# A change to a kernel

A Trainium2 kernel in Tile. Each change is traced through the code before it is run; then its result is given, and at the end why.

## The inputs

From the reference program:

~~~python
D_MODEL = 1024
BATCH = 1
SEQ = 2048
DEPTH = 1
HEAD_DIM = 64
MIX_WIDTH = D_MODEL
FOX_HEADS = (MIX_WIDTH // 2) // HEAD_DIM
SWA_Q_HEADS = (MIX_WIDTH // 2) // HEAD_DIM
SWA_KV_HEADS = 2
SWA_GROUP = SWA_Q_HEADS // SWA_KV_HEADS
WINDOW = 128
Q_BLOCK = 128
ROPE_THETA = 10000.0
RMS_EPS = 1e-6
FOX_W = FOX_HEADS * HEAD_DIM
SWA_W = SWA_Q_HEADS * HEAD_DIM
SWA_KV_W = SWA_KV_HEADS * HEAD_DIM
IN_SIZES = (FOX_W, FOX_W, FOX_W, FOX_HEADS, FOX_W, SWA_W, SWA_KV_W, SWA_KV_W, SWA_W)
IN_WIDTH = FOX_W * 4 + FOX_HEADS + SWA_W * 2 + SWA_KV_W * 2
kernel_name = "hybrid_fox_swa_sink_parallel_heads"
_drawn_inputs = setup_inputs
def setup_inputs(seed: int = 0) -> dict:
    key = jax.random.key(seed)
    ks = jax.random.split(key, 12)
    x = jax.random.normal(ks[0], (BATCH, SEQ, D_MODEL), jnp.float32)
    c = jax.random.normal(ks[1], (BATCH, D_MODEL), jnp.float32)
    positions = jnp.broadcast_to(jnp.arange(SEQ, dtype=jnp.int32)[None, :], (BATCH, SEQ))
    w_ada = jax.random.normal(ks[2], (DEPTH, D_MODEL, 3 * D_MODEL), jnp.float32) * (0.5 * D_MODEL ** -0.5)
    b_ada = jax.random.normal(ks[3], (DEPTH, 3 * D_MODEL), jnp.float32) * 0.02
    g_pre = 1.0 + 0.1 * jax.random.normal(ks[4], (DEPTH, D_MODEL), jnp.float32)
    w_in = jax.random.normal(ks[5], (DEPTH, D_MODEL, IN_WIDTH), jnp.float32) * D_MODEL ** -0.5
    b_fgate = jax.random.uniform(ks[6], (DEPTH, FOX_HEADS), jnp.float32, 1.0, 4.0)
    sinks = jax.random.normal(ks[7], (DEPTH, SWA_Q_HEADS), jnp.float32)
    w_out = jax.random.normal(ks[8], (DEPTH, MIX_WIDTH, D_MODEL), jnp.float32) * MIX_WIDTH ** -0.5
    g_post = 1.0 + 0.1 * jax.random.normal(ks[9], (DEPTH, D_MODEL), jnp.float32)
    return {"x": x, "c": c, "positions": positions, "w_ada": w_ada, "b_ada": b_ada,
            "g_pre": g_pre, "w_in": w_in, "b_fgate": b_fgate, "sinks": sinks,
            "w_out": w_out, "g_post": g_post}
def setup_inputs(seed=0):
    import zlib
    import numpy as np
    out = dict(_drawn_inputs(seed))
    spreads = {}
    factors = {'sinks': 8.0}
    for name, (base, spread) in spreads.items():
        noise = np.random.default_rng([zlib.crc32(name.encode()), seed]).standard_normal(out[name].shape)
        drawn = base * np.exp(spread * noise) if base else spread * noise
        out[name] = __import__('jax').numpy.asarray(drawn.astype(out[name].dtype))
    for name, factor in factors.items():
        out[name] = (out[name] * factor).astype(out[name].dtype)
    return out
~~~

## The kernel

This version passes the check below. Parts that the changes do not touch are left out, as marked.

~~~python
import math
from contextlib import ExitStack
import concourse.bass as bass
import concourse.tile as tile
from concourse import mybir
from concourse.bass_isa import ReduceOp
from concourse.masks import make_identity
from concourse._compat import with_exitstack
F32 = mybir.dt.float32
F32R = mybir.dt.float32r
F16 = mybir.dt.float16
BF16 = mybir.dt.bfloat16
I32 = mybir.dt.int32
AF = mybir.ActivationFunctionType
ALU = mybir.AluOpType
AX = mybir.AxisListType
P = 128
S = 2048
D = 1024
KT = D // P
NB = S // P
CH = 512
NCH = S // CH
HALF = 1024
EPS = 1e-6
PS_SCALE = 2.0 ** -25
NEG = -1.0e30
VB = P + 8
LIFT = 10.0 * math.log(2.0)
LIFT_A = 3.0 * math.log(2.0)
XA, XB, XC = 2.0 ** 15, 2.0 ** 6, 2.0 ** -5
XM, XR, VW = 66, 69, 129
TWO_PI = 2.0 * math.pi
OFF_QA, OFF_KA, OFF_VA, OFF_FA, OFF_ZA = 0, 512, 1024, 1536, 1544
OFF_QB, OFF_KB, OFF_VB, OFF_ZB = 2056, 2568, 2696, 2824
# ... lines 36 to 52 left out
):
    nc = tc.nc
    V, A, G, PE, SP = nc.vector, nc.scalar, nc.gpsimd, nc.tensor, nc.sync
    xs, os_ = x[0], out[0]
    w_ada0, w_in0, w_out0 = w_ada[0], w_in[0], w_out[0]
    DRAM = bass.MemoryType.DRAM
    PSUM = bass.MemoryType.PSUM
    dram = ctx.enter_context(tc.tile_pool(name="dram", bufs=1, space=DRAM))
    bkx = ExitStack()
    ps_bk = bkx.enter_context(tc.tile_pool(name="ps_bk", bufs=1, space=PSUM, reuse_waits="tile"))
    psx = ExitStack()
    ps_x = psx.enter_context(tc.tile_pool(name="ps_x", bufs=5, space=PSUM, reuse_waits="tile"))
    const = ctx.enter_context(tc.tile_pool(name="const", bufs=1))
    small = ctx.enter_context(tc.tile_pool(name="small", bufs=4))
    o_d = [dram.tile([CH, D], F32, name=f"o_d{t}") for t in range(NCH)]
    z_d = dram.tile([KT, P, S], F32, name="z_d")
    cs_d = dram.tile([32, S], F32, name="cs_d")
    sn_d = dram.tile([2, 32, S], F32, name="sn_d")
    mx_d = [dram.tile([P, 1], F32, name=f"mx_d{n}") for n in range(3)]
    gg_d = dram.tile([P, D], F32, name="gg_d")
    def sm(n, tag):
        return small.tile([P, n], F32, tag=tag, name=tag)
    def pow2_floor(dst, src, bits_tag):
        t = sm(1, bits_tag)
        V.tensor_scalar(t[:], src, 1.0e-30, None, op0=ALU.max)
        V.tensor_scalar(dst.bitcast(I32), t[:].bitcast(I32), 0x7F800000, None, op0=ALU.bitwise_and)
    def rsqrt_mean(dst, ss, n):
        v = sm(n, "rs_v")
        V.tensor_scalar(v[:], ss, 1.0 / D, EPS, op0=ALU.mult, op1=ALU.add)
        y = sm(n, "rs_y")
        h = small.tile([P, n], I32, tag="rs_h", name="rs_h")
        V.tensor_scalar(h[:], v[:].bitcast(I32), 1, None, op0=ALU.logical_shift_right)
        V.tensor_scalar(y[:].bitcast(I32), h[:], -1, 0x5F3759DF, op0=ALU.mult, op1=ALU.add)
        for it in range(3):
            t = sm(n, "rs_t")
            V.tensor_tensor(t[:], y[:], y[:], op=ALU.mult)
            V.tensor_tensor(t[:], t[:], v[:], op=ALU.mult)
            V.tensor_scalar(t[:], t[:], -0.5, 1.5, op0=ALU.mult, op1=ALU.add)
            y2 = dst if it == 2 else sm(n, "rs_y")
            V.tensor_tensor(y2[:], y[:], t[:], op=ALU.mult)
            y = y2
    right = ExitStack()
    hpool = right.enter_context(tc.tile_pool(name="hpool", bufs=1, side="right"))
    wpool = right.enter_context(tc.tile_pool(name="wpool", bufs=2, side="right"))
    wpq = right.enter_context(tc.tile_pool(name="wpq", bufs=1, side="right"))
    mxp = right.enter_context(tc.tile_pool(name="mxp", bufs=3, side="right"))
    early = ExitStack()
    def early_pool(name, bufs):
        return early.enter_context(tc.tile_pool(name=name, bufs=bufs, side="right", reuse_waits="tile"))
    xin, hst, vbw = early_pool("xin", 5), early_pool("hst", 3), early_pool("vbw", 1)
    swx = ExitStack()
    swc = swx.enter_context(tc.tile_pool(name="swc", bufs=1))
    hT = [hpool.tile([P, 2, KT, CH], F16, name=f"hT{i}") for i in range(NCH)]
    cosT = swc.tile([P, S], F32, name="cosT")
    sinT = swc.tile([P, S], F32, name="sinT")
    pH = const.tile([P, 1], F32, name="pH")
    Gp = const.tile([P, KT], F32, name="Gp")
    Shp = const.tile([P, KT], F32, name="Shp")
    ident = const.tile([P, P], F32, name="ident")
    identb = const.tile([P, P], BF16, name="identb")
    identh = const.tile([P, P], F16, name="identh")
    dmaskT = const.tile([P, P], BF16, name="dmaskT")
    lift = const.tile([P, 1], F32, name="lift")
    pfl = const.tile([P, 1], F32, name="pfl")
    csum = const.tile([P, 8, NB], F32, name="csum")
    dmask = const.tile([P, P], BF16, name="dmask")
    triu = const.tile([P, P], F32, name="triu")
    ones = const.tile([P, P], F32, name="ones")
    sil = const.tile([P, KT], F32, name="sil")
    kf = const.tile([P, 1], F32, name="kf")
    bmask = const.tile([P, 2 * P], F32, name="bmask")
    bfg = const.tile([P, 8], F32, name="bfg")
    snk = const.tile([P, 8], F32, name="snk")
    def kappa(pw, name):
        kap = const.tile([P, 1], F32, name=f"kap_{name}")
        V.tensor_scalar(kap[:], pw[:], pH[:], 0.125, op0=ALU.mult, op1=ALU.mult)
        return kap
    bk = [ps_bk.tile([P, CH], F32, name=f"bk{n}") for n in range(3)]
    held, order_ = set(), [0, 1, 2]
    def bank(hold=False):
        n = next(n for n in order_ if n not in held)
        order_.remove(n)
        order_.append(n)
        if hold:
            held.add(n)
        return n
    def release(n):
        held.discard(n)
        order_.remove(n)
        order_.append(n)
    late = []
    def after(n, f):
        late.append([n, f])
    def tick():
        now = [f for n, f in late if n <= 1]
        late[:] = [[n - 1, f] for n, f in late if n > 1]
        for f in now:
            f()
    wq = {}
    kaps_seen = []
    def w_load(key, pieces):
        width = VB if key == "vb" else P
        raw = (vbw if key == "vb" else wpool).tile([P, KT, width], F32, tag="wraw", name=f"wr_{key}")
        o = 0
        for col0, n in pieces:
            G.dma_start(raw[:, :, o:o + n], w_in0[:, col0:col0 + n].rearrange("(k p) n -> p k n", p=P))
            o += n
        wq[key] = [raw]
    def w_max(key):
        mx = sm(1, "w_mx")
        V.tensor_reduce(mx[:], wq[key][0][:], axis=AX.XY, op=ALU.max, apply_absolute_value=True)
        md = mx_d[len(kaps_seen) % 3]
        kaps_seen.append(key)
        G.dma_start(md[:], mx[:])
        wq[key].append(md)
    def w_back(key):
        mxr = mxp.tile([P, P], F32, tag="mxr", name="mxr")
        G.dma_start(mxr[:], wq[key].pop().rearrange("p o -> (p o)").partition_broadcast(P))
        wq[key].append(mxr)
    def w_split(key, floor):
        raw, mxr = wq[key]
# ... lines 174 to 184 left out
        whl = pool.tile([P, 2, KT, width], F16, tag="whl", name=f"wh_{key}")
# ... lines 186 to 189 left out
    scl, isc, czs, facs, kaps = {}, {}, {}, {}, {}
    def col(name):
        return const.tile([P, 1], F32, name=name)
# ... lines 193 to 214 left out
    def pieces(key):
        kind, j = key[:2], int(key[2:] or 0)
        if kind == "vb":
            return [(OFF_VB, P), (OFF_FA, 8)]
        if kind == "qk":
            return [(OFF_QA + j * 64, 64), (OFF_KA + j * 64, 64)]
        return [({"qb": OFF_QB, "kb": OFF_KB, "va": OFF_VA, "za": OFF_ZA, "zb": OFF_ZB}[kind] + j * P, P)]
    def proj_units(key, ci, evac):
        st_ = {}
        def unit(k):
            if k == 0:
                st_[0] = bank(True)
            whl, ps = wq[key], bk[st_[0]][:]
            for n, (a, b) in enumerate(((0, 0), (0, 1), (1, 0))):
                PE.matmul(ps, whl[:, a, k, :], hT[ci][:, b, k, :],
                          start=(k == 0 and n == 0), stop=(k == KT - 1 and n == 2))
            if k == KT - 1:
                evac(ps, lambda: release(st_[0]))
        return [lambda k=k: unit(k) for k in range(KT)]
    def value_units(key, ci, dst):
        st_ = {}
        def unit(n_):
            if n_ == 0:
                st_[0] = bank(True)
# ... lines 239 to 248 left out
                def low():
                    for h in range(2):
                        V.scalar_tensor_tensor(lo[:, :, h], pv4[:, :, h], PS_SCALE, hi[:, :, h],
                                               op0=ALU.mult, op1=ALU.subtract)
                    release(st_[0])
                after(2, low)
        return [lambda n=n: unit(n) for n in range(8)]
    def evac_z(kt, key, ci):
        def evac(ps, free):
            t = op_.tile([P, CH], F32, tag="tz", name="tz")
            def mul():
                V.scalar_tensor_tensor(t[:], t[:], 1.0, ps, op0=ALU.add, op1=ALU.mult)
                free()
                G.dma_start(z_d[kt, :, ci * CH:(ci + 1) * CH], t[:])
            after(1, lambda: A.activation(t[:], ps, AF.Tanh, scale=czs[key][:]))
            after(2, mul)
        return evac
    xt, rstd = {}, {}
    def load_x(t):
        xt[t] = xin.tile([P, D], F32, tag="xt", name=f"xt{t}")
        SP.dma_start(xt[t][:], xs[t * P:(t + 1) * P, :])
    def squares(ci):
        rstd[ci] = sm(4, "ss"), sm(4, "rst")
        for u in range(4):
            junk = hst.tile([P, D], BF16, tag="junk", name="junk", bufs=1)
            A.activation(junk[:], xt[ci * 4 + u][:], AF.Square, accum_out=rstd[ci][0][:, u:u + 1])
    def normal(ci):
        ss, rst = rstd.pop(ci)
        rsqrt_mean(rst, ss[:], 4)
        for u in range(4):
            t = ci * 4 + u
            V.tensor_scalar(xt[t][:], xt[t][:], rst[:, u:u + 1], None, op0=ALU.mult)
    def turn_x(ci, k):
        px = ps_x.tile([P, CH], F32, tag="x", name="px")
        for u in range(4):
            PE.transpose(px[:, u * P:(u + 1) * P], xt[ci * 4 + u][:, k * P:(k + 1) * P], ident[:])
        hf = hst.tile([P, CH], F32, tag="hf", name="hf")
        def split():
            V.tensor_copy(hT[ci][:, 0, k, :], hf[:])
            V.tensor_tensor(hT[ci][:, 1, k, :], hf[:], hT[ci][:, 0, k, :], op=ALU.subtract)
        after(1, lambda: A.activation(hf[:], px[:], AF.Identity, scale=Gp[:, k:k + 1], bias=Shp[:, k:k + 1]))
        after(2, split)
    start = ExitStack()
    st = start.enter_context(tc.tile_pool(name="start", bufs=1, reuse_waits="tile"))
    wad = start.enter_context(tc.tile_pool(name="wad", bufs=8, reuse_waits="tile"))
    with tc.manual_schedule():
        rows = st.tile([P, P], F32, name="rows")
        posi = st.tile([P, CH], I32, name="posi")
        ifr = st.tile([P, 1], F32, name="ifr")
# ... lines 298 to 304 left out
        def load_ada(half, k):
            wa[half, k] = wad.tile([P, D], F32, tag="wa", name=f"wa{half}{k}")
            SP.dma_start(wa[half, k][:], w_ada0[k * P:(k + 1) * P, half * D:(half + 1) * D])
# ... lines 308 to 322 left out
        cols = st.tile([P, 40], F32, name="cols")
        V.tensor_copy(cols[:], bk[0][:, :40])
        th = st.tile([P, KT], F32, name="th")
        A.activation(th[:], cols[:, 0:8], AF.Tanh, scale=0.5)
        hc = st.tile([P, KT], F32, name="hc")
# ... lines 328 to 338 left out
        zero = st.tile([P, 2 * P], F32, name="zero")
        V.memset(zero[:], 0.0)
        bm1 = st.tile([P, 2 * P], F32, name="bm1")
        G.affine_select(bm1[:], zero[:], [[-1, 2 * P]], ALU.is_ge, NEG, base=P, channel_multiplier=1)
        G.affine_select(bmask[:], bm1[:], [[1, 2 * P]], ALU.is_ge, NEG, base=-1, channel_multiplier=-1)
        dm32 = st.tile([P, P], F32, name="dm32")
        G.affine_select(dm32[:], zero[:, :P], [[-1, P]], ALU.is_ge, NEG, base=0, channel_multiplier=1)
        dm32t = st.tile([P, P], F32, name="dm32t")
        G.affine_select(dm32t[:], zero[:, :P], [[1, P]], ALU.is_ge, NEG, base=0, channel_multiplier=-1)
        G.affine_select(triu[:], ones[:], [[1, P]], ALU.is_ge, 0.0, base=0, channel_multiplier=-1)
        ang = st.tile([P, CH], F32, name="ang")
        kh = st.tile([P, CH], F32, name="kh")
        kl = st.tile([P, CH], F32, name="kl")
        V.tensor_copy(ang[:], posi[:])
        V.tensor_scalar(ang[:], ang[:], ifr[:], None, op0=ALU.mult)
        MAGIC = 1.5 * 2.0 ** 23
# ... lines 355 to 360 left out
        for _ in range(3):
# ... lines 362 to 369 left out
        PI_IN = 3.1415925
        V.tensor_scalar(ang[:], ang[:], PI_IN, -PI_IN, op0=ALU.min, op1=ALU.max)
        sp_ = st.tile([P, CH], F32, name="sp_")
        sn_ = st.tile([P, CH], F32, name="sn_")
        cs_ = st.tile([P, CH], F32, name="cs_")
# ... lines 375 to 389 left out
        acc = st.tile([P, D], F32, name="acc")
# ... lines 391 to 404 left out
        def col8(name):
            return st.tile([P, KT], F32, name=name)
# ... lines 407 to 418 left out
        bmx = st.tile([P, 1], F32, name="bmx")
        V.tensor_reduce(bmx[:], bnd[:], axis=AX.X, op=ALU.max)
        PE.transpose(bk[0][0:1, 0:P], bmx[:], ident[:])
        bm = st.tile([1, 1], F32, name="bm")
# ... lines 423 to 425 left out
        ipH = st.tile([P, 1], F32, name="ipH")
# ... lines 427 to 444 left out
    def open_fox():
        early.close()
        fxv = right.enter_context(tc.tile_pool(name="fxv", bufs=1, side="right", reuse_waits="tile"))
        vt = fx["vt"] = fxv.tile([P, NB, 8, VW], F16, name="vt")
        lk = fx["lk"] = fxv.tile([P, NB, XR], F16, name="lk")
        fx["lq"] = [fxv.tile([P, 4, XR], F16, name=f"lq{n}") for n in range(2)]
# ... lines 451 to 457 left out
    def va_units(j, ci):
        rows_ = slice(4 * ci, 4 * ci + 4)
        heads = slice(2 * j, 2 * j + 2)
        return value_units(f"va{j}", ci, lambda: (fx["vt"][:, rows_, heads, 0:64], fx["vt"][:, rows_, heads, 65:VW]))
    swa = ExitStack()
    def swa_pool(name, bufs, **kw):
        return swa.enter_context(tc.tile_pool(name=name, bufs=bufs, reuse_waits="tile", **kw))
    op_ = swa_pool("op", 3)
    onp = swa_pool("onp", 4)
    stp = swa_pool("stp", 2)
# ... lines 468 to 473 left out
    fl = fap.tile([P, NB, 8], F32, name="fl")
    kst = [kvp.tile([P, 2, S], F16, name=f"kst{g}") for g in range(2)]
    vb = kvp.tile([P, NB, 2, P], F16, name="vb")
    def evac_rope(ci, finish, pool):
        cols_ = slice(ci * CH, (ci + 1) * CH)
        def evac(ps, free):
            qf = swt.tile([P, CH], F32, tag="qf", name="qf")
            qs = swt.tile([P, CH], F32, tag="qs", name="qs")
            qc = op_.tile([P, CH], F32, tag="tz", name="qc")
            stg = pool.tile([P, 2, CH], F16, tag="st", name="stb")
            def copy():
                A.activation(qf[:], ps, AF.Copy, scale=PS_SCALE)
                for r in range(4):
                    SP.dma_start(qs[32 * r:32 * r + 32, :], qf[32 * (r ^ 1):32 * (r ^ 1) + 32, :])
            def cos():
                V.scalar_tensor_tensor(qc[:], ps, PS_SCALE, cosT[:, cols_], op0=ALU.mult, op1=ALU.mult)
                free()
            def low():
                V.tensor_tensor(stg[:, 1, :], qc[:], stg[:, 0, :], op=ALU.subtract)
                finish(stg)
            after(1, copy)
            after(2, cos)
            after(5, lambda: G.tensor_tensor(qs[:], qs[:], sinT[:, cols_], op=ALU.mult))
            after(6, lambda: V.tensor_tensor(qc[:], qc[:], qs[:], op=ALU.add))
            after(7, lambda: A.activation(stg[:, 0, :], qc[:], AF.Copy))
            after(8, low)
        return evac
    def kb_units(ci):
        cols_ = slice(ci * CH, (ci + 1) * CH)
        def finish(stg):
            for g in range(2):
                for h in range(2):
                    SP.dma_start(kst[g][64 * h:64 * h + 64, :, cols_], stg[64 * g:64 * g + 64, :, :])
        return proj_units("kb", ci, evac_rope(ci, finish, stp))
    def vb_units(ci):
        st_ = {}
        def unit(n_):
            u = n_ // 2
            if n_ % 4 == 0:
# ... lines 513 to 522 left out
                def high():
                    for h in range(2):
                        A.activation(vb[:, t0:t0 + 2, h, 0:64], ps2[:, :, 64 * h:64 * h + 64], AF.Copy, scale=PS_SCALE)
                def low():
                    for h in range(2):
                        V.scalar_tensor_tensor(vb[:, t0:t0 + 2, h, 64:128], ps2[:, :, 64 * h:64 * h + 64], PS_SCALE,
                                               vb[:, t0:t0 + 2, h, 0:64], op0=ALU.mult, op1=ALU.subtract)
                    V.scalar_tensor_tensor(fl[:, t0:t0 + 2, :], ps2[:, :, P:VB], kf[:],
                                           bfg[:].unsqueeze(1).broadcast_to([P, 2, 8]), op0=ALU.mult, op1=ALU.add)
                    release(n)
# ... lines 533 to 535 left out
    def gates():
        nf = fap.tile([P, NB, 8], F32, name="nf")
        V.tensor_scalar(nf[:], fl[:], -1.0, None, op0=ALU.mult)
        na = fap.tile([P, NB, 8], F32, name="na")
        V.tensor_tensor(na[:], fl[:], nf[:], op=ALU.min)
        def logs():
            A.activation(na[:], na[:], AF.Exp)
            A.activation(na[:], na[:], AF.Ln, bias=1.0)
        def sums():
# ... lines 545 to 549 left out
            cm = fap.tile([P, 2, NB, 8], F32, name="cm")
            V.tensor_copy(cm[:].rearrange("p a t h -> p (a t h)"), pc[:, 0:2 * P])
            tot = fap.tile([P, 8], F32, name="tot")
            V.memset(tot[:], 0.0)
            def add4(t0):
                for t in range(t0, t0 + 4):
                    V.tensor_tensor(csum[:, :, t], cm[:, 0, t, :], tot[:], op=ALU.add)
                    V.tensor_tensor(tot[:], tot[:], cm[:, 1, t, :], op=ALU.add)
# ... lines 558 to 562 left out
    def qb_units(j, ci):
        def finish(stg):
            ab[j, ci] = stg
        return proj_units(f"qb{j}", ci, evac_rope(ci, finish, abp))
    class Window:
        def __init__(self, j, i):
            self.j, self.i, self.g = j, i, j // 2
            self.k0 = max(i - 1, 0)
            self.w = (i + 1 - self.k0) * P
            self.nk = self.w // P
        def scores(self):
            w, i = self.w, self.i
            self.pss = ps_s.tile([P, 2, CH], F32, tag="s", name="pss")
            q, qo = ab[self.j, i // 4], (i % 4) * P
            for n, (a, b) in enumerate(((0, 0), (0, 1), (1, 0))):
                for h in range(2):
                    r = slice(64 * h, 64 * h + 64)
                    PE.matmul(self.pss[:, h, :w], q[r, a, qo:qo + P],
                              kst[self.g][r, b, self.k0 * P:(i + 1) * P], start=(n == 0), stop=(n == 2))
        def maxima(self):
            w, moff = self.w, 2 * P - self.w
            key = f"qb{self.j}"
            snk2 = snk[:, 2 * self.j:2 * self.j + 2]
            self.sm_ = sws.tile([P, 2, 2 * P + 1], F32, tag="ss", name="sm_")
            G.tensor_copy(self.sm_[:, :, w:w + 1], snk2.unsqueeze(2))
            m = sm(2, "b_m")
            for h in range(2):
                V.tensor_tensor_reduce(self.sm_[:, h, :w], self.pss[:, h, :w], bmask[:, moff:], scale=scl[key][:],
                                       scalar=snk2[:, h:h + 1], op0=ALU.add, op1=ALU.max, accum_out=m[:, h:h + 1])
            self.nb = sm(2, "b_nb")
            V.tensor_scalar(self.nb[:], m[:], -1.0, LIFT, op0=ALU.mult, op1=ALU.add)
        def exps(self):
            w, nb_ = self.w, self.nb
            self.rs = sm(2, "b_rs")
            for h in range(2):
                A.activation(self.sm_[:, h, :w + 1], self.sm_[:, h, :w + 1], AF.Exp, bias=nb_[:, h:h + 1],
                             accum_out=self.rs[:, h:h + 1])
        def turn(self):
            nk = self.nk
            px = ps_t.tile([P, 4, P], F32, tag="t", name="pxb")
            for h in range(2):
                for b in range(nk):
                    PE.transpose(px[:, h * nk + b, :], self.sm_[:, h, b * P:(b + 1) * P], ident[:])
            self.ptt = ptp.tile([P, 8, P], F16, tag="pt", name="ptb")
            hi, lo = self.ptt[:, 0:2 * nk, :], self.ptt[:, 2 * nk:4 * nk, :]
            def low():
                V.tensor_tensor(lo, px[:, 0:2 * nk, :], hi, op=ALU.subtract)
                self.rinv = sm(2, "b_ri")
                V.reciprocal(self.rinv[:], self.rs[:])
            after(2, lambda: A.activation(hi, px[:, 0:2 * nk, :], AF.Copy))
            after(3, low)
        def pv(self):
            nk, j, i = self.nk, self.j, self.i
            po = ps_pv.tile([P, 2, 64], F32, tag="pv", name="pob")
            for h in range(2):
                for b in range(nk):
                    for n, (pp_, vv) in enumerate(((0, 0), (0, 1), (1, 0))):
                        PE.matmul(po[:, h, :], self.ptt[:, (pp_ * 2 + h) * nk + b, :],
                                  vb[:, self.k0 + b, self.g, 64 * vv:64 * vv + 64],
                                  start=(b == 0 and n == 0), stop=(b == nk - 1 and n == 2))
            def out_():
                on = onp.tile([P, P], F32, tag="on", name="on")
                V.tensor_tensor(on[:].rearrange("p (h d) -> p h d", h=2), po[:],
                                self.rinv[:].unsqueeze(2).broadcast_to([P, 2, 64]), op=ALU.mult)
                G.dma_start(o_d[i // 4][(i % 4) * P:(i % 4 + 1) * P, (4 + j) * P:(5 + j) * P], on[:])
            after(1, out_)
    pkeys, punits = [], []
    def add(key, us):
        if key not in pkeys and key not in ("kb", "vb"):
            at = len(punits) - (24 if key[:2] == "za" else 0)
            for n, (lead, f) in enumerate(((42, lambda: w_load(key, pieces(key))), (30, lambda: w_max(key)),
                                           (20, lambda: w_back(key)), (8, lambda: w_done(key)))):
                if key != "zb0" or lead == 8:
                    events.setdefault(max(at - lead, n), []).append(f)
        if key not in pkeys:
            pkeys.append(key)
        punits.extend(us)
    events = {}
# ... lines 641 to 645 left out
    def at_slice(n, f):
        events.setdefault(n, []).append(f)
# ... lines 648 to 669 left out
    N_PRO = len(punits)
# ... lines 671 to 678 left out
    N_SWA = len(punits)
    for ci in range(2):
        add("va3", va_units(3, ci))
    def evac_qk(hd, ci):
        cols_ = slice(ci * CH, (ci + 1) * CH)
        def evac(ps, free):
            T = Ts[hd % 2]
            stg = stp.tile([P, 2, CH], F16, tag="st", name="stq")
            def lo():
                V.scalar_tensor_tensor(stg[:, 1, :], ps, PS_SCALE, stg[:, 0, :], op0=ALU.mult, op1=ALU.subtract)
                free()
                for n in range(2):
                    SP.dma_start(T[0:64, n, cols_], stg[0:64, 0, :])
                SP.dma_start(T[64:128, 3, cols_], stg[64:128, 0, :])
                SP.dma_start(T[0:64, 2:4, cols_], stg[64:128, :, :])
                SP.dma_start(T[64:128, 1, cols_], stg[0:64, 1, :])
            after(1, lambda: A.activation(stg[:, 0, :], ps, AF.Copy, scale=PS_SCALE))
            after(2, lo)
        return evac
    def qk_units(hd, ci):
        return proj_units(f"qk{hd}", ci, evac_qk(hd, ci))
    def za_units(hd, n):
        j, ci = hd // 2, 2 * (hd % 2) + n
        return proj_units(f"za{j}", ci, evac_z(j, f"za{j}", ci))
# ... lines 703 to 708 left out
    for hd in range(1, 9):
# ... lines 710 to 715 left out
    pos = [0]
    def fill(n, each=None):
        for _ in range(n):
            for f in events.pop(pos[0], []):
                f()
            punits[pos[0]]()
            pos[0] += 1
            if each:
                each()
    cnt = [0]
    def tick2():
        cnt[0] += 1
        if cnt[0] % 2 == 0:
            tick()
    swa_order = tc.manual_schedule()
    with swa_order:
        fill(N_PRO, tick2)
        for _ in range(4):
            tick()
        psx.close()
        ps_s = swa_pool("ps_s", 1, space=PSUM)
# ... lines 737 to 739 left out
        NW = len(windows)
# ... lines 741 to 759 left out
        tick()
        fill(5)
        windows[NW - 2].pv()
        tick()
        fill(5)
        tick()
        fill(6)
        windows[NW - 1].pv()
        tick()
        tick()
    swa.close()
    swx.close()
    fox = ExitStack()
    def fox_pool(name, bufs, **kw):
        return fox.enter_context(tc.tile_pool(name=name, bufs=bufs, reuse_waits="tile", **kw))
    ps_st = fox_pool("ps_st", 2, space=PSUM)
    ps_po = fox_pool("ps_po", 1, space=PSUM)
    op_ = fox_pool("opa", 2)
    stp = fox_pool("stpa", 3)
    fxq = fox_pool("fxq", 1, side="right")
    fxp = fox_pool("fxp", 2, side="right")
    fxh = fox_pool("fxh", 4, side="right")
    gat = fox_pool("gat", 1, side="right")
    gacc = gat.tile([P, D], F32, name="gacc")
    gw = {}
    def gate_load(k):
        gw[k] = gat.tile([P, D], F32, tag="gw", name=f"gw{k}")
        src = {KT: b_ada[0, 2 * D:3 * D].partition_broadcast(P), KT + 1: g_post[0].partition_broadcast(P)}
        G.dma_start(gw[k][:], src[k] if k in src else w_ada0[k * P:(k + 1) * P, 2 * D:3 * D])
    def gate_use(k):
        if k == 0:
            V.tensor_scalar(gacc[:], gw[k][:], sil[:, 0:1], None, op0=ALU.mult)
        elif k < KT:
            V.scalar_tensor_tensor(gacc[:], gw[k][:], sil[:, k:k + 1], gacc[:], op0=ALU.mult, op1=ALU.add)
        elif k == KT:
            for n in range(2):
                cc = slice(n * CH, (n + 1) * CH)
                pg = bk[bank()][:]
                PE.matmul(pg, ones[:], gacc[:, cc], start=True, stop=True)
                V.tensor_tensor(gw[k][:, cc], pg, gw[k][:, cc], op=ALU.add)
            V.tensor_copy(gacc[:], gw[k][:])
        else:
            V.tensor_tensor(gacc[:], gacc[:], gw[k][:], op=ALU.mult)
            G.dma_start(gg_d[:], gacc[:])
    def ext_rows(src, dst):
        px = bk[bank()][:]
        for u in range(4):
            PE.matmul(px[0:XR, u * P:(u + 1) * P], src[:, u, :], identh[:], start=True, stop=True)
        after(1, lambda: A.activation(dst, px[64:XR, :], AF.Copy))
    vt, lk, lq = fx["vt"], fx["lk"], fx["lq"]
    Ts = [fxq.tile([P, 4, S], F16, name=f"T{n}") for n in range(2)]
    def key_limbs(hd):
        cv = sm(NB, "a_cv")
        V.tensor_scalar(cv[:], csum[:, hd, :], isc[f"qk{hd}"][:], None, op0=ALU.mult)
        for col, x_, nx in ((64, XA, True), (65, XB, True), (68, XC, False)):
            V.tensor_scalar(lk[:, :, col], cv[:], 1.0 / x_, None, op0=ALU.mult)
            if nx:
                cv2 = sm(NB, "a_cv")
                V.scalar_tensor_tensor(cv2[:], lk[:, :, col], -x_, cv[:], op0=ALU.mult, op1=ALU.add)
                cv = cv2
    def key_rows(hd, c_):
        ext_rows(lk[:, 4 * c_:4 * c_ + 4, :], Ts[hd % 2][64:XR, 2, c_ * CH:(c_ + 1) * CH])
    mxt = {}
    def max_units(hd, ci):
        T = Ts[hd % 2]
        def seg(u, pc):
            if (u, pc) == (0, 0):
                mxt[hd, ci] = sm(16, "a_m")
            m3 = mxt[hd, ci][:].rearrange("p (u c) -> p u c", u=4)
            i = 4 * ci + u
            w = CH if pc < ci else (u + 1) * P
            mx = bk[bank()][:]
            PE.matmul(mx[:, :w], T[0:XM, 0, i * P:(i + 1) * P], T[0:XM, 2, pc * CH:pc * CH + w],
                      start=True, stop=pc < ci)
            if pc == ci:
                PE.matmul(mx[:, w - P:w], identb[:], dmask[:], start=False, stop=True)
            V.tensor_reduce(m3[:, u, pc:pc + 1], mx[:, :w], axis=AX.X, op=ALU.max)
# ... lines 837 to 849 left out
        def ext():
            ext_rows(lq[ci % 2], T[64:XR, 0, ci * CH:(ci + 1) * CH])
# ... lines 852 to 854 left out
    class Step:
        def __init__(self, hd, ci, blocks, first, last):
            self.hd, self.ci, self.first, self.last = hd, ci, first, last
            self.blocks, o = [], 0
            for b in blocks:
                u0 = max(0, b - 4 * ci)
                self.blocks.append((b, u0, o))
                o += CH - u0 * P
            self.w = o
        def scores(self):
            T, ci = Ts[self.hd % 2], self.ci
            self.st = ps_st.tile([P, 2 * CH], F32, tag="st", name="sta")
            for b, u0, o in self.blocks:
                w = CH - u0 * P
                kb_ = slice(b * P, (b + 1) * P)
                qc = slice(ci * CH + u0 * P, (ci + 1) * CH)
                diag = b >= 4 * ci
                PE.matmul(self.st[:, o:o + w], T[:, 3, kb_], T[:, 1, qc], start=True, stop=False)
                PE.matmul(self.st[:, o:o + w], T[0:XR, 2, kb_], T[0:XR, 0, qc], start=False, stop=not diag)
                if diag:
                    PE.matmul(self.st[:, o:o + P], identb[:], dmaskT[:], start=False, stop=True)
        def exp32(self):
            self.p32 = fxp.tile([P, 2 * CH], F32, tag="p32", name="p32")
            A.activation(self.p32[:, :self.w], self.st[:, :self.w], AF.Exp, scale=scl[f"qk{self.hd}"][:], bias=lift[:])
        def exp16(self):
            self.ph = fxh.tile([P, 2, 2 * CH], F16, tag="ph", name="pha")
            A.activation(self.ph[:, 0, :self.w], self.st[:, :self.w], AF.Exp, scale=scl[f"qk{self.hd}"][:], bias=lift[:])
        def low(self):
            V.tensor_tensor(self.ph[:, 1, :self.w], self.p32[:, :self.w], self.ph[:, 0, :self.w], op=ALU.subtract)
        def pv(self):
            hd, ph = self.hd, self.ph
            if self.first:
                self.po_[0] = ps_po.tile([P, 4, 65], F32, tag="po", name="poa")
            po = self.po_[0]
            for n, (b, u0, o) in enumerate(self.blocks):
                for u in range(u0, 4):
                    pq = slice(o + (u - u0) * P, o + (u - u0 + 1) * P)
                    PE.matmul(po[:, u, :], ph[:, 0, pq], vt[:, b, hd, 0:65],
                              start=(self.first and n == 0 and u == 0), stop=False)
                    PE.matmul(po[:, u, 0:64], ph[:, 0, pq], vt[:, b, hd, 65:VW], start=False, stop=False)
                    PE.matmul(po[:, u, :], ph[:, 1, pq], vt[:, b, hd, 0:65], start=False,
                              stop=(self.last and n == len(self.blocks) - 1))
            if self.last:
                rinv = sm(4, "a_ri")
                V.reciprocal(rinv[:], po[:, :, 64])
                on = op_.tile([P, 4, 64], F32, tag="ona", name="ona")
                V.tensor_tensor(on[:], po[:, :, 0:64], rinv[:].unsqueeze(2).broadcast_to([P, 4, 64]), op=ALU.mult)
                SP.dma_start(o_d[self.ci][:, hd * 64:(hd + 1) * 64].rearrange("(u p) d -> p u d", p=P), on[:])
        po_ = {}
    steps = []
    for hd in range(8):
        for ci in range(NCH):
            bl = [[b, b + 1] for b in range(0, 4 * ci + 4, 2)]
            steps += [Step(hd, ci, b, n == 0, n == len(bl) - 1) for n, b in enumerate(bl)]
    NS = len(steps) // 8
    munits, ext = [], None
    for hd in range(8):
        for ci in range(NCH):
            us, ext2 = max_units(hd, ci)
            munits += us[:2] + ([ext] if ext else []) + us[2:]
            ext = ext2
    munits.append(ext)
    M_HEAD, M_LEAD, PV_LAG = 44, 26, 2
    with tc.manual_schedule():
        mi = 0
        for n in range(2):
            for c_ in range(NCH):
                ext_rows(lq[0], Ts[n][64:XR, 0, c_ * CH:(c_ + 1) * CH])
                tick()
        fill(8, tick2)
        key_limbs(0)
        for c_ in range(NCH):
            key_rows(0, c_)
            tick()
        while pos[0] < N_V3 or mi < M_LEAD:
            if pos[0] < N_V3:
                fill(1)
            if mi < M_LEAD and pos[0] >= N_QK0 - 10:
                munits[mi]()
                mi += 1
            tick2()
        for _ in range(3):
            tick()
        steps[0].scores()
        p0, p_tot = pos[0], len(punits) - pos[0]
        w_all = sum(s.w for s in steps)
        w_acc = 0
        for s, stp_ in enumerate(steps):
            hd, r = divmod(s, NS)
            w_acc += stp_.w
            npn = p0 + min(p_tot, 48 * 8 * w_acc // w_all) - pos[0]
            m_goal = min(len(munits), M_LEAD + int(round((s + 1) * M_HEAD / NS)))
            todo = []
            nmn = m_goal - mi
            a = b = 0
            while a < npn or b < nmn:
                if b >= nmn or (a < npn and a * nmn <= b * npn):
                    todo.append(lambda: fill(1))
                    a += 1
                else:
                    todo.append(munits[mi + b])
                    b += 1
            mi = m_goal
            half = (len(todo) + 1) // 2
            if r == 2 and hd + 1 < 8:
                key_limbs(hd + 1)
            if s + 1 < len(steps):
                steps[s + 1].scores()
            stp_.exp32()
            tick()
            if s:
                steps[s - 1].low()
            for u in todo[:half]:
                u()
            stp_.exp16()
            tick()
            if s >= PV_LAG:
                steps[s - PV_LAG].pv()
            for u in todo[half:]:
                u()
            if 3 <= r < 7 and hd + 1 < 8:
                key_rows(hd + 1, r - 3)
            if s % 8 == 0 and s // 8 < KT + 2:
                gate_load(s // 8)
            if s % 8 == 6 and s // 8 < KT + 2:
                gate_use(s // 8)
        assert pos[0] == len(punits) and mi == len(munits) and not events
        tick()
        tick()
        steps[-1].low()
        for n in range(PV_LAG, 0, -1):
            steps[-n].pv()
    fox.close()
    bkx.close()
    right.close()
    ps_mm = ctx.enter_context(tc.tile_pool(name="ps_y", bufs=2, space=PSUM, reuse_waits="tile"))
    ps_s = ctx.enter_context(tc.tile_pool(name="ps_o", bufs=2, space=PSUM, reuse_waits="tile"))
    def out_pool(name, bufs, side):
        return ctx.enter_context(tc.tile_pool(name=name, bufs=bufs, side=side, reuse_waits="tile"))
    wo = out_pool("wo", 1, "right")
    wor = out_pool("wor", 2, "right")
    oin = out_pool("oin", 2, "left")
    yp = out_pool("yp", 2, "left")
    wohl = wo.tile([P, 2, KT, D], F32R, name="wohl")
    for k in range(KT):
        raw = wor.tile([P, D], F32, tag="raw", name="woraw")
        SP.dma_start(raw[:], w_out0[k * P:(k + 1) * P, :])
        fac = facs[f"za{k}" if k < 4 else f"zb{k - 4}"]
        A.activation(wohl[:, 0, k, :], raw[:], AF.Copy, scale=fac[:])
        V.scalar_tensor_tensor(wohl[:, 1, k, :], raw[:], fac[:], wohl[:, 0, k, :].bitcast(F32),
                               op0=ALU.mult, op1=ALU.subtract)
    gg = wo.tile([P, D], F32, name="gg2")
    SP.dma_start(gg[:], gg_d[:])
    for t in range(NB):
        rows_ = slice(t * P, (t + 1) * P)
        onat = oin.tile([P, D], F32, tag="onat", name="onat")
        SP.dma_start(onat[:], o_d[t // 4][(t % 4) * P:(t % 4 + 1) * P, :])
        zc = oin.tile([P, KT, P], F32, tag="zc", name="zc")
        SP.dma_start(zc[:], z_d[:, :, rows_].rearrange("k p n -> p k n"))
        pot = ps_s.tile([P, KT, P], F32, tag="s", name="pot")
        for k in range(KT):
            PE.transpose(pot[:, k, :], onat[:, k * P:(k + 1) * P], ident[:])
        V.tensor_tensor(zc[:], pot[:], zc[:], op=ALU.mult)
        ohl = oin.tile([P, 2, KT, P], F32R, tag="ohl", name="ohl")
        A.activation(ohl[:, 0], zc[:], AF.Copy)
        V.tensor_tensor(ohl[:, 1], zc[:], ohl[:, 0].bitcast(F32), op=ALU.subtract)
        xr = yp.tile([P, D], F32, tag="xr", name="xr")
        SP.dma_start(xr[:], xs[rows_, :])
        yg = yp.tile([P, D], F32, tag="yg", name="yg")
        ss = sm(2, "y_ss")
        for n in range(2):
            py = ps_mm.tile([P, CH], F32, tag="mm", name="py")
            cc = slice(n * CH, (n + 1) * CH)
            for k in range(KT):
                for m_, (a, b) in enumerate(((0, 0), (0, 1), (1, 0))):
                    PE.matmul(py[:], ohl[:, a, k, :], wohl[:, b, k, cc],
                              start=(k == 0 and m_ == 0), stop=(k == KT - 1 and m_ == 2))
            junk = yp.tile([P, CH], BF16, tag="yj", name="yj")
            A.activation(junk[:], py[:], AF.Square, accum_out=ss[:, n:n + 1])
            V.tensor_tensor(yg[:, cc], py[:], gg[:, cc], op=ALU.mult)
        V.tensor_tensor(ss[:, 0:1], ss[:, 0:1], ss[:, 1:2], op=ALU.add)
        rst = sm(1, "y_rs")
        rsqrt_mean(rst, ss[:, 0:1], 1)
        V.scalar_tensor_tensor(yg[:], yg[:], rst[:], xr[:], op0=ALU.mult, op1=ALU.add)
        SP.dma_start(os_[rows_, :], yg[:])
_INS = ["x", "c", "positions", "w_ada", "b_ada", "g_pre", "w_in", "b_fgate", "sinks", "w_out", "g_post"]
_OUTS = [((1, S, D), "float32")]
def kernel(**inputs):
    import numpy as _np
    import concourse.bacc as _bacc
    import concourse.tile as _tile
    from concourse import mybir as _mybir
    from concourse.bass_utils import run_bass_kernel_spmd as _run
    nc = _bacc.Bacc("TRN2", target_bir_lowering=False, num_devices=1)
    arrays, args = {}, []
    for name in _INS:
        a = _np.ascontiguousarray(inputs[name])
        arrays[f"in_{name}_dram"] = a
        args.append(nc.dram_tensor(f"in_{name}_dram", a.shape, _mybir.dt.from_np(a.dtype), kind="ExternalInput").ap())
    freq = _np.array([[10000.0 ** (-(j % 32) / 32.0)] for j in range(P)], _np.float32)
    arrays["in_freq_dram"] = freq
    args.append(nc.dram_tensor("in_freq_dram", freq.shape, _mybir.dt.from_np(freq.dtype), kind="ExternalInput").ap())
    for i, (shape, dtype) in enumerate(_OUTS):
        dt = _mybir.dt.from_np(_np.dtype(dtype))
        args.append(nc.dram_tensor(f"out_{i}_dram", shape, dt, kind="ExternalOutput").ap())
    with _tile.TileContext(nc) as tc:
        hybrid_layer(tc, *args)
    r = _run(nc, [arrays], core_ids=[0])
    return r.results[0]["out_0_dram"]
~~~

## The check

Each version is built for the chip and then run in the instruction-level simulator with its race detector on. The run must end, and the outputs must be finite and agree with the reference within bounds. A version can fail by a data race, a semaphore race, a deadlock, NaN or inf, wrong values, a read of memory that it has not written, or a refusal by the build. The simulator fills memory that was never written with NaN and refuses most reads of bytes that still belong to an earlier tile. Tile gives a tile its slot at its first write; tiles of one tag take their slots in the order in which the code first writes them, while other ready work may be reordered; a deadlock over slots is found when the kernel is built.

## Change 1, to the kernel above

~~~diff
--- before.py
+++ after.py
@@ -69,7 +69,6 @@
     cs_d = dram.tile([32, S], F32, name="cs_d")
     sn_d = dram.tile([2, 32, S], F32, name="sn_d")
     mx_d = [dram.tile([P, 1], F32, name=f"mx_d{n}") for n in range(3)]
-    gg_d = dram.tile([P, D], F32, name="gg_d")
     def sm(n, tag):
         return small.tile([P, n], F32, tag=tag, name=tag)
     def pow2_floor(dst, src, bits_tag):
@@ -777,9 +776,10 @@
     op_ = fox_pool("opa", 2)
     stp = fox_pool("stpa", 3)
     fxq = fox_pool("fxq", 1, side="right")
-    fxp = fox_pool("fxp", 2, side="right")
-    fxh = fox_pool("fxh", 4, side="right")
     gat = fox_pool("gat", 1, side="right")
+    fxs = ExitStack()
+    fxp = fxs.enter_context(tc.tile_pool(name="fxp", bufs=2, side="right", reuse_waits="tile"))
+    fxh = fxs.enter_context(tc.tile_pool(name="fxh", bufs=4, side="right", reuse_waits="tile"))
     gacc = gat.tile([P, D], F32, name="gacc")
     gw = {}
     def gate_load(k):
@@ -800,7 +800,6 @@
             V.tensor_copy(gacc[:], gw[k][:])
         else:
             V.tensor_tensor(gacc[:], gacc[:], gw[k][:], op=ALU.mult)
-            G.dma_start(gg_d[:], gacc[:])
     def ext_rows(src, dst):
         px = bk[bank()][:]
         for u in range(4):
@@ -915,6 +914,93 @@
             ext = ext2
     munits.append(ext)
     M_HEAD, M_LEAD, PV_LAG = 44, 26, 2
+    def w_slot(n):
+        i, r = divmod(n, 4)
+        a, m = divmod(r, 2)
+        return hT[i][:, a, 4 * m:4 * m + 4, :].rearrange("p k n -> p (k n)").bitcast(F32R)
+    w_raw = {}
+    def w_out_load(m):
+        k, cc = m // 2, slice((m % 2) * CH, (m % 2 + 1) * CH)
+        w_raw[m] = stp.tile([P, CH], F32, tag="st", name=f"wo{m}")
+        SP.dma_start(w_raw[m][:], w_out0[k * P:(k + 1) * P, cc])
+    def w_out_split(m):
+        k, cc = m // 2, slice((m % 2) * CH, (m % 2 + 1) * CH)
+        fac = facs[f"za{k}" if k < 4 else f"zb{k - 4}"]
+        raw, hi = w_raw.pop(m), w_slot(k)[:, cc]
+        A.activation(hi, raw[:], AF.Copy, scale=fac[:])
+        V.scalar_tensor_tensor(w_slot(8 + k)[:, cc], raw[:], fac[:], hi.bitcast(F32), op0=ALU.mult, op1=ALU.subtract)
+    oio = {}
+    class Out:
+        def __init__(self, t):
+            self.t = t
+        def load(self):
+            t = self.t
+            rows_ = slice(t * P, (t + 1) * P)
+            self.o = wpool.tile([P, D], F32, tag="wraw", name="onat")
+            SP.dma_start(self.o[:], o_d[t // 4][(t % 4) * P:(t % 4 + 1) * P, :])
+            self.z = wpool.tile([P, KT, P], F32, tag="whl", name="zc")
+            SP.dma_start(self.z[:], z_d[:, :, rows_].rearrange("k p n -> p k n"))
+            self.x = oio["x"]()
+            SP.dma_start(self.x[:], xs[rows_, :])
+        def turn(self, h):
+            px = bk[bank()][:].rearrange("p (k n) -> p k n", k=4)
+            ks = slice(4 * h, 4 * h + 4)
+            for k in range(4):
+                PE.transpose(px[:, k, :], self.o[:, (4 * h + k) * P:(4 * h + k + 1) * P], ident[:])
+            v = Ts[0][:, 2 * (self.t % 2):2 * (self.t % 2) + 2, :].bitcast(F32R).rearrange("p a (k n) -> p a k n", k=KT)
+            self.hl = v
+            after(1, lambda: V.tensor_tensor(self.z[:, ks, :], px, self.z[:, ks, :], op=ALU.mult))
+            after(2, lambda: A.activation(v[:, 0, ks, :], self.z[:, ks, :], AF.Copy))
+            after(3, lambda: V.tensor_tensor(v[:, 1, ks, :], self.z[:, ks, :], v[:, 0, ks, :].bitcast(F32),
+                                             op=ALU.subtract))
+        def product(self, n, k):
+            cc = slice(n * CH, (n + 1) * CH)
+            if k == 0:
+                self.b = bank(True)
+                if n == 0:
+                    self.y = oio["y"]()
+                    self.ss = sm(2, "y_ss")
+            py, b = bk[self.b][:], self.b
+            for m_, (i, j) in enumerate(((0, 0), (0, 1), (1, 0))):
+                PE.matmul(py, self.hl[:, i, k, :], w_slot(8 * j + k)[:, cc],
+                          start=(k == 0 and m_ == 0), stop=(k == KT - 1 and m_ == 2))
+            if k < KT - 1:
+                return
+            def evac():
+                junk = stp.tile([P, 2, CH], BF16, tag="st", name="yj")
+                A.activation(junk[:, 0, :], py, AF.Square, accum_out=self.ss[:, n:n + 1])
+                V.tensor_tensor(self.y[:, cc], py, gacc[:, cc], op=ALU.mult)
+                release(b)
+            after(1, evac)
+            if n == 1:
+                after(3, self.store)
+        def store(self):
+            ss, y = self.ss, self.y
+            V.tensor_tensor(ss[:, 0:1], ss[:, 0:1], ss[:, 1:2], op=ALU.add)
+            rst = sm(1, "y_rs")
+            rsqrt_mean(rst, ss[:, 0:1], 1)
+            V.scalar_tensor_tensor(y[:], y[:], rst[:], self.x[:], op0=ALU.mult, op1=ALU.add)
+            SP.dma_start(os_[self.t * P:(self.t + 1) * P, :], y[:])
+    outs = [Out(t) for t in range(NB)]
+    ounits = [lambda: outs[0].turn(0), lambda: outs[0].turn(1)]
+    for t in range(NB):
+        for q in range(16):
+            ounits.append(lambda t=t, q=q: outs[t].product(q // 8, q % 8))
+            if t + 1 < NB and q in (4, 7):
+                ounits.append(lambda t=t, q=q: outs[t + 1].turn(int(q == 7)))
+    opos = [0]
+    N_IN = 2 + 2 * 18
+    oio["x"] = lambda: wpq.tile([P, D], F32, tag="whl", name="xr")
+    oio["y"] = lambda: gat.tile([P, D], F32, tag="gw", name="yg")
+    def ofill(n, each=None):
+        for _ in range(n):
+            n_, q = divmod(opos[0] - 2, 18)
+            if opos[0] >= 2 and q == 0 and 2 <= n_ + 2 < NB:
+                outs[n_ + 2].load()
+            ounits[opos[0]]()
+            opos[0] += 1
+            if each:
+                each()
     with tc.manual_schedule():
         mi = 0
         for n in range(2):
@@ -937,19 +1023,22 @@
             tick()
         steps[0].scores()
         p0, p_tot = pos[0], len(punits) - pos[0]
-        w_all = sum(s.w for s in steps)
+        w_all = sum(s.w for s in steps[:7 * NS])
         w_acc = 0
         for s, stp_ in enumerate(steps):
             hd, r = divmod(s, NS)
             w_acc += stp_.w
-            npn = p0 + min(p_tot, 48 * 8 * w_acc // w_all) - pos[0]
+            npn = p0 + min(p_tot, 8 + p_tot * w_acc // w_all) - pos[0]
+            fil = fill
+            if hd == 7 and r >= 7:
+                npn, fil = N_IN * (r - 6) // (NS - 7) - opos[0], ofill
             m_goal = min(len(munits), M_LEAD + int(round((s + 1) * M_HEAD / NS)))
             todo = []
             nmn = m_goal - mi
             a = b = 0
             while a < npn or b < nmn:
                 if b >= nmn or (a < npn and a * nmn <= b * npn):
-                    todo.append(lambda: fill(1))
+                    todo.append(lambda: fil(1))
                     a += 1
                 else:
                     todo.append(munits[mi + b])
@@ -974,69 +1063,35 @@
                 u()
             if 3 <= r < 7 and hd + 1 < 8:
                 key_rows(hd + 1, r - 3)
+            if hd == 7 and 1 <= r <= 8:
+                w_out_split(2 * r - 2)
+                w_out_split(2 * r - 1)
+            if hd == 7 and r < 8:
+                w_out_load(2 * r)
+                w_out_load(2 * r + 1)
+            if hd == 7 and r in (5, 6):
+                outs[r - 5].load()
             if s % 8 == 0 and s // 8 < KT + 2:
                 gate_load(s // 8)
             if s % 8 == 6 and s // 8 < KT + 2:
                 gate_use(s // 8)
-        assert pos[0] == len(punits) and mi == len(munits) and not events
-        tick()
+        assert pos[0] == len(punits) and mi == len(munits) and opos[0] == N_IN and not events
         tick()
         steps[-1].low()
         for n in range(PV_LAG, 0, -1):
             steps[-n].pv()
+        tick()
+        tick()
+        fxs.close()
+        oiop = fox_pool("oio", 2, side="right")
+        oio["x"] = lambda: oiop.tile([P, D], F32, tag="xr", name="xr")
+        oio["y"] = lambda: oiop.tile([P, D], F32, tag="yg", name="yg")
+        ofill(len(ounits) - opos[0], tick2)
+        for _ in range(4):
+            tick()
     fox.close()
     bkx.close()
     right.close()
-    ps_mm = ctx.enter_context(tc.tile_pool(name="ps_y", bufs=2, space=PSUM, reuse_waits="tile"))
-    ps_s = ctx.enter_context(tc.tile_pool(name="ps_o", bufs=2, space=PSUM, reuse_waits="tile"))
-    def out_pool(name, bufs, side):
-        return ctx.enter_context(tc.tile_pool(name=name, bufs=bufs, side=side, reuse_waits="tile"))
-    wo = out_pool("wo", 1, "right")
-    wor = out_pool("wor", 2, "right")
-    oin = out_pool("oin", 2, "left")
-    yp = out_pool("yp", 2, "left")
-    wohl = wo.tile([P, 2, KT, D], F32R, name="wohl")
-    for k in range(KT):
-        raw = wor.tile([P, D], F32, tag="raw", name="woraw")
-        SP.dma_start(raw[:], w_out0[k * P:(k + 1) * P, :])
-        fac = facs[f"za{k}" if k < 4 else f"zb{k - 4}"]
-        A.activation(wohl[:, 0, k, :], raw[:], AF.Copy, scale=fac[:])
-        V.scalar_tensor_tensor(wohl[:, 1, k, :], raw[:], fac[:], wohl[:, 0, k, :].bitcast(F32),
-                               op0=ALU.mult, op1=ALU.subtract)
-    gg = wo.tile([P, D], F32, name="gg2")
-    SP.dma_start(gg[:], gg_d[:])
-    for t in range(NB):
-        rows_ = slice(t * P, (t + 1) * P)
-        onat = oin.tile([P, D], F32, tag="onat", name="onat")
-        SP.dma_start(onat[:], o_d[t // 4][(t % 4) * P:(t % 4 + 1) * P, :])
-        zc = oin.tile([P, KT, P], F32, tag="zc", name="zc")
-        SP.dma_start(zc[:], z_d[:, :, rows_].rearrange("k p n -> p k n"))
-        pot = ps_s.tile([P, KT, P], F32, tag="s", name="pot")
-        for k in range(KT):
-            PE.transpose(pot[:, k, :], onat[:, k * P:(k + 1) * P], ident[:])
-        V.tensor_tensor(zc[:], pot[:], zc[:], op=ALU.mult)
-        ohl = oin.tile([P, 2, KT, P], F32R, tag="ohl", name="ohl")
-        A.activation(ohl[:, 0], zc[:], AF.Copy)
-        V.tensor_tensor(ohl[:, 1], zc[:], ohl[:, 0].bitcast(F32), op=ALU.subtract)
-        xr = yp.tile([P, D], F32, tag="xr", name="xr")
-        SP.dma_start(xr[:], xs[rows_, :])
-        yg = yp.tile([P, D], F32, tag="yg", name="yg")
-        ss = sm(2, "y_ss")
-        for n in range(2):
-            py = ps_mm.tile([P, CH], F32, tag="mm", name="py")
-            cc = slice(n * CH, (n + 1) * CH)
-            for k in range(KT):
-                for m_, (a, b) in enumerate(((0, 0), (0, 1), (1, 0))):
-                    PE.matmul(py[:], ohl[:, a, k, :], wohl[:, b, k, cc],
-                              start=(k == 0 and m_ == 0), stop=(k == KT - 1 and m_ == 2))
-            junk = yp.tile([P, CH], BF16, tag="yj", name="yj")
-            A.activation(junk[:], py[:], AF.Square, accum_out=ss[:, n:n + 1])
-            V.tensor_tensor(yg[:, cc], py[:], gg[:, cc], op=ALU.mult)
-        V.tensor_tensor(ss[:, 0:1], ss[:, 0:1], ss[:, 1:2], op=ALU.add)
-        rst = sm(1, "y_rs")
-        rsqrt_mean(rst, ss[:, 0:1], 1)
-        V.scalar_tensor_tensor(yg[:], yg[:], rst[:], xr[:], op0=ALU.mult, op1=ALU.add)
-        SP.dma_start(os_[rows_, :], yg[:])
 _INS = ["x", "c", "positions", "w_ada", "b_ada", "g_pre", "w_in", "b_fgate", "sinks", "w_out", "g_post"]
 _OUTS = [((1, S, D), "float32")]
 def kernel(**inputs):
~~~

### Trace

1. The hunks in order.
 - `gg_d` and its DMA go; the gate row stays in `gacc` (pool `gat`).
 - `gat` opens before `fxp` and `fxh`, which move to the stack `fxs`.
 - New: `w_slot` (views of `hT`), `w_out_load`/`w_out_split` (tag `st` of `stp`), and class `Out`. It uses tags `wraw` and `whl` of `wpool`, `whl` of `wpq`, `gw` of `gat`, banks `bk`, and planes of `Ts[0]`.
 - `ofill`, `N_IN = 38`, and the first suppliers of `x` and `y`.
 - Pacing: `w_all` covers seven heads; head 7 from r = 7 runs `ofill`.
 - Head 7 gains loads, splits and `outs[r - 5].load()` at r = 5, 6.
 - The tail closes `fxs`, opens `oio` and runs the rest; the old output loop goes.

2. Pacing. Each head has 2+4+6+8 = 20 steps, so `NS` is 20. The widths sum to 1280+3328+5376+7424 = 17408 per head, so `w_all` is 121856. At the end of head 6, `w_acc == w_all` and the `min` gives `p_tot`. Every `punits` entry is therefore issued before head 7, and steps r = 0..6 of head 7 have `npn` = 0.

3. Does the faster pace overwrite `Ts` while an older head reads it? The loop that builds these units is left out. If it has 48 units per head and 16 at the end, `p_tot` is 352, a rate of 50.3 per head plus 8. If `qk7` comes first in its block, its chunk 0 is complete at unit 296, which is at 5.727 heads, in head 5 at about r = 14. Head 5 last reads key chunk 0 in the scores of r = 13, issued during r = 12. Chunk 1 would complete at about r = 17, and its last reader is the scores of r = 15. That is clear under this order; the exact order is unseen.

4. `hT` reuse. `w_out_split(0)` comes at head 7, r = 1, after all projection matmuls. `w_slot(n)` takes four k planes of 512 F16, 2048 elements, which are 1024 four-byte elements, matching `D`. n = 0..15 gives i = 0..3, a = 0..1, m = 0..1, all distinct. The factors for `za` and `zb` exist once those weights are done. This closes.

5. `Ts[0]` reuse. Head 7 uses `Ts[1]`. The last scores of head 6 are issued before head 7's r = 1, and `turn` first runs at r = 7. Two planes of 2048 F16 form [P, 2, 1024] of four bytes. The two slots by `self.t % 2` are disjoint.

6. Space. `fxp` has 2×4096 bytes and `fxh` 4×4096, 24 KiB closed; `oio` takes two tags × 2 × 4096 = 16 KiB in that place. It fits.

7. The `stp` tiles. `w_out_load` at step r writes two tiles with three slots; `w_out_split` of the previous two comes first in the step. Slots taken at r: two, plus the previous two already read. It closes as far as the slots go, provided the SP queue advances.

8. `x` tiles. The supplier in the steps is `oio["x"] = lambda: wpq.tile([P, D], F32, tag="whl", name="xr")`, and `wpq` is opened with `bufs=1`. Both tiles have 4096 bytes per partition, and with `bufs=1` there is exactly one slot. At r = 5, `outs[0].load()` issues `SP.dma_start(self.x[:], xs[rows_, :])` and takes it. At r = 6, `outs[1].load()` issues the same DMA for a second tile of this tag. When is the first one released?

9. The only reader of out 0's `x` is `V.scalar_tensor_tensor(y[:], y[:], rst[:], self.x[:], ...)` in `store`, put behind `after(3, self.store)` by the product n = 1, k = 7. That is the last unit of out 0, index 19. With `npn = 38 * (r - 6) // 13 - opos`, goals are r = 7: 2, r = 8: 5, r = 9: 8, r = 12: 17, r = 13: 20. The store thus comes at r = 13 or later. The DMA of out 1's `x` stands at r = 6 in the code and needs the slot that this store frees.

10. Could the SP DMA merely wait while others go on to the store? The region is `tc.manual_schedule()`, so code order holds on each queue. The Trainium skill states that DMA engines do not wait on semaphores; the wait happens on the issuing sequencer, so SP stops at that DMA. Behind it on SP, at r = 7, come `w_out_load(14)` and `w_out_load(15)`. At r = 8, `w_out_split(14)` has A.activation and V.scalar_tensor_tensor read that tile. Both stand in front of out 0's store on their in-order queues.

11. The cycle is closed: SP's `x` DMA for out 1 waits for V's store of out 0; V's store is behind V's split of piece 14; the split waits for its load; the load is behind the `x` DMA on SP. If the slot must be free at the first write in code order, the same point stops the scheduler even earlier. `x` is a separate tile per `Out`, so no aliasing lets the second DMA through.

12. Could `wpq` have more slots, or out 0's `x` lose its reader? `bufs=1` is printed, and no line between r = 5 and r = 13 consumes `outs[0].x`. A further instance follows: `ofill` at `opos == 2` calls `outs[2].load()` with the same supplier, three live tiles for one slot.

13. Remaining places. The `z` of out 2 shares `wpool`'s two `whl` slots and is loaded while ticks of out 0's `turn` are still pending, the same pattern in a weaker form. The `y` tiles have one slot also, but out 1's first write at its n = 0 evacuation follows out 0's store by two steps (behind unit 28 at r = 16, two ticks per step), so that one is ordered. For banks, at most one is held by `product` while `turn` takes another; three exist, and `munits` ends near r = 7 of head 7.

14. Operand legality. The F32R views are written by A and V and read by matmul as F32R on both sides; `junk` is BF16 in SBUF; V reads one PSUM input in each instruction. `gacc` is final at s = 78, well before head 7. No refusal shows before the slots are assigned.

15. Weighing. The slot cycle on `wpq` tag `whl` holds on every schedule that keeps code order and is found when the kernel is built, before any values exist. The pacing against `Ts` is only possible and depends on unseen lines. The forecast is a deadlock, with SP's load of out 1's `x` waiting for out 0's store.

Verdict before the run: it deadlocks (chance of passing: 5 in 100).

### Result

The version deadlocked.

~~~text
DeadlockException: Deadlock detected!
Tile xr_15253 (needed by I-15254, InstDMACopy from kernel.py::944) is waiting for a slot of tag 'whl' of pool 'wpq' (bufs=1); all of that tag's slots are held by xr_15204.
If the tiles on a line above must be live at the same time, raise bufs= for their tag or give some of them another tag.
  line 1115, in kernel: with _tile.TileContext(nc) as tc:
~~~

## Trying a fix

Steps 8 to 11 found this: `xr_15204` holds the one `whl` slot of `wpq` that `xr_15253` needs. Each x load moves beside its second product. The pacing also holds that product chain until out 0's pending turns, including its `z` and low half, are issued.

~~~diff
--- before.py
+++ after.py
@@ -941,6 +941,4 @@
             self.z = wpool.tile([P, KT, P], F32, tag="whl", name="zc")
             SP.dma_start(self.z[:], z_d[:, :, rows_].rearrange("k p n -> p k n"))
-            self.x = oio["x"]()
-            SP.dma_start(self.x[:], xs[rows_, :])
         def turn(self, h):
             px = bk[bank()][:].rearrange("p (k n) -> p k n", k=4)
@@ -961,4 +959,7 @@
                     self.y = oio["y"]()
                     self.ss = sm(2, "y_ss")
+                else:
+                    self.x = oio["x"]()
+                    SP.dma_start(self.x[:], xs[self.t * P:(self.t + 1) * P, :])
             py, b = bk[self.b][:], self.b
             for m_, (i, j) in enumerate(((0, 0), (0, 1), (1, 0))):
@@ -1032,5 +1033,5 @@
             fil = fill
             if hd == 7 and r >= 7:
-                npn, fil = N_IN * (r - 6) // (NS - 7) - opos[0], ofill
+                npn, fil = 2 + (N_IN - 2) * max(r - 8, 0) // (NS - 9) - opos[0], ofill
             m_goal = min(len(munits), M_LEAD + int(round((s + 1) * M_HEAD / NS)))
             todo = []
~~~

Out 0's store comes at r = 15; out 1's x load is unit 30, at r = 17, so one slot serves both. Products start at r = 9, after both turns of out 0 have written their low halves and freed `z`; goals still end at 38. No space is added. The unseen pacing lines, the reuse of `Ts` and the handover to `oio` remain risks, but the visible order favours a pass. Chance of passing: 80 in 100.

The patched version was refused by the build.

~~~text
DOES NOT COMPILE: [INTERNAL_ERROR] [NCC_INLA001] Unhandled exception with message: === BIR verification failed ===
Reason: Instruction output is consumed by FP32r matmult I-15368 but is not rounded to FP32r
Instruction: I-477
Opcode: TensorCopy
Instruction Source: (TensorCopy: I-477)Source Kernel "kernel:"File "kernel.py",line 286
Output index: 0
Argument AP:
Access Pattern: [[8192,128],[1,512]]
Offset: 0
Memory Location: {hT0_103}@SB<0,163808>(128x16384)#Internal DebugInfo: <hT0_103||[128, 2, 8, 512]>
[cut]
~~~

### A second try, on top of the first

The first deadlock is gone, and a refusal that it hid now shows. `I-15368`, an FP32r matmul, consumes `hT0_103`, while `I-477`, the F16 `TensorCopy` of `split` at the file's line 286, also writes that location and is not rounded to FP32r. The change set this off: `w_slot` bitcasts `hT` to F32R, where the old loop had `wohl` to itself. The verifier evidently counts the earlier F16 writer too. `Ts[0]`, viewed as F32R by `turn`, has the same slip; the message is cut after `hT0`. A separate `wohl` takes 64 KiB while `hT` still occupies its own 64 KiB. The repair therefore views both as F32, as the `gacc` matmul does. Full fp32 operands need no low halves, so one product replaces three.

~~~diff
--- before.py
+++ after.py
@@ -918,5 +918,5 @@
         i, r = divmod(n, 4)
         a, m = divmod(r, 2)
-        return hT[i][:, a, 4 * m:4 * m + 4, :].rearrange("p k n -> p (k n)").bitcast(F32R)
+        return hT[i][:, a, 4 * m:4 * m + 4, :].rearrange("p k n -> p (k n)").bitcast(F32)
     w_raw = {}
     def w_out_load(m):
@@ -927,7 +927,5 @@
         k, cc = m // 2, slice((m % 2) * CH, (m % 2 + 1) * CH)
         fac = facs[f"za{k}" if k < 4 else f"zb{k - 4}"]
-        raw, hi = w_raw.pop(m), w_slot(k)[:, cc]
-        A.activation(hi, raw[:], AF.Copy, scale=fac[:])
-        V.scalar_tensor_tensor(w_slot(8 + k)[:, cc], raw[:], fac[:], hi.bitcast(F32), op0=ALU.mult, op1=ALU.subtract)
+        A.activation(w_slot(k)[:, cc], w_raw.pop(m)[:], AF.Copy, scale=fac[:])
     oio = {}
     class Out:
@@ -946,10 +944,8 @@
             for k in range(4):
                 PE.transpose(px[:, k, :], self.o[:, (4 * h + k) * P:(4 * h + k + 1) * P], ident[:])
-            v = Ts[0][:, 2 * (self.t % 2):2 * (self.t % 2) + 2, :].bitcast(F32R).rearrange("p a (k n) -> p a k n", k=KT)
+            v = Ts[0][:, 2 * (self.t % 2):2 * (self.t % 2) + 2, :].bitcast(F32).rearrange("p a (k n) -> p a k n", k=KT)
             self.hl = v
             after(1, lambda: V.tensor_tensor(self.z[:, ks, :], px, self.z[:, ks, :], op=ALU.mult))
             after(2, lambda: A.activation(v[:, 0, ks, :], self.z[:, ks, :], AF.Copy))
-            after(3, lambda: V.tensor_tensor(v[:, 1, ks, :], self.z[:, ks, :], v[:, 0, ks, :].bitcast(F32),
-                                             op=ALU.subtract))
         def product(self, n, k):
             cc = slice(n * CH, (n + 1) * CH)
@@ -963,7 +959,5 @@
                     SP.dma_start(self.x[:], xs[self.t * P:(self.t + 1) * P, :])
             py, b = bk[self.b][:], self.b
-            for m_, (i, j) in enumerate(((0, 0), (0, 1), (1, 0))):
-                PE.matmul(py, self.hl[:, i, k, :], w_slot(8 * j + k)[:, cc],
-                          start=(k == 0 and m_ == 0), stop=(k == KT - 1 and m_ == 2))
+            PE.matmul(py, self.hl[:, 0, k, :], w_slot(k)[:, cc], start=(k == 0), stop=(k == KT - 1))
             if k < KT - 1:
                 return
~~~

No FP32r matmul is left in the printed code, so the rounding rule has no consumer in `hT` or `Ts[0]`. The eight full fp32 products per bank cover what high and low halves did, and every view read is written first. Pacing, slots and space stay as in the first try. The `oio` handover and the unseen `qk` order against `Ts` are still untested by values, a moderate risk. Chance of passing: 80 in 100.

The patched version passed the check.

The pass confirms the two repairs together in the simulator, including the values; it was not run on a chip. The slot cycle is cured and the FP32r refusal has no consumer left. The patch gives up the split FP32r products for plain fp32 ones and issues no output unit at r = 8. No run tested that pacing hunk alone. `w_slot(8 + k)` and the second plane of `v` now stand unused.

## Why change 1 failed

In manual order, a tile's first write must not wait for a release that itself needs work queued behind that write on the same engine; this follows from the code and the deadlock message. A location that an FP32r matmul reads must have no unrounded `TensorCopy` among its writers, by the second run's message. Before the change, `yp` gave `xr` two slots outside any manual schedule, and `wohl` was an F32R tile of its own.

On a chip. The build stops while the instructions are being ordered, so no program exists and nothing reaches a chip.

The trace in hindsight. Steps 8 to 11 decided it. The goals 2, 5, 8, 17 and 20 and unit 19 recount correctly.

Step 14 missed the refusal: it looked at the writers of the F32R views, but not at the F16 writes that `hT` had already received from `split`.

Step 13 is right that out 2's `z` is loaded while ticks of out 0's `turn` are pending, but "the same pattern in a weaker form" says too much. The last pending subtraction on V stands behind `w_out_split(14)`, whose load is on SP at r = 7, ahead of that `z` DMA, so no cycle closes.

The trace also missed an order of values. If the left-out `max_units` give 44 units per head, `turn(0)` falls before the second tick of r = 7 and its low half is written at the second tick of r = 8. Unit 2, in the first half of r = 8, would have read that half before it was written. The failing version's values were never run, so this is not tested. The patched version first starts products at r = 9, then drops the low half.

Step 3 rests on left-out unit order; the pass of the patched version, which keeps the pacing of `punits`, shows no wrong value from it.

To carry over. When loads are issued ahead inside a manual schedule, find the reader that frees the slot each new tile will take, however many slots the tag has, and check that it stands before that new tile's first write, or at least needs nothing queued behind that write on the same engine. When an old tile is reused through an F32R view for a matmul, check every writer the tile has ever had, and not only those of the view.
